# A change to a kernel

A Trainium2 kernel in raw Bass. Each change is traced through the code before it is run; then its result is given, and at the end why.

## The inputs

From the reference program:

~~~python
D_MODEL = 1024
BATCH = 1
SEQ = 256
DEPTH = 2
HGRN_HEADS = 4
HGRN_DIM = 128
HGRN_WIDTH = HGRN_HEADS * HGRN_DIM
RET_HEADS = 4
RET_DIM = 128
RET_WIDTH = RET_HEADS * RET_DIM
SWA_Q_HEADS = 8
SWA_KV_HEADS = 2
SWA_DIM = 64
SWA_Q_WIDTH = SWA_Q_HEADS * SWA_DIM
SWA_KV_WIDTH = SWA_KV_HEADS * SWA_DIM
WINDOW = 128
SWA_BLOCK = 128
N_BRANCHES = 3
CHUNK = 64
ROPE_THETA = 10000.0
N_MEM = 256
X_HEADS = 4
X_DIM = D_MODEL // X_HEADS
PEER_HEADS = 8
PEER_N_KEYS = 128
PEER_N_EXPERTS = PEER_N_KEYS * PEER_N_KEYS
PEER_TOPK = 16
PEER_QDIM = 256
PEER_HALF = PEER_QDIM // 2
PEER_TOK_BLOCK = 128
EPS = 1e-6
NEG_BIG = -1e30
TINY = 1e-30
IN_SIZES = (HGRN_WIDTH,) * 4 + (RET_WIDTH,) * 4 + (SWA_Q_WIDTH, SWA_KV_WIDTH, SWA_KV_WIDTH, N_BRANCHES * D_MODEL)
IN_COLS = int(sum(IN_SIZES))
IN_SPLITS = tuple(int(c) for c in np.cumsum(IN_SIZES)[:-1])
kernel_name = 'hybrid_hgrn2_retnet_swa_peer'
_drawn_inputs = setup_inputs
def setup_inputs(seed: int = 0) -> dict:
    key = jax.random.key(seed)
    ks = jax.random.split(key, 24)
    f32 = jnp.float32
    nrm = lambda k, shape, scale: jax.random.normal(k, shape, f32) * scale
    gain = lambda k, shape: 1.0 + 0.02 * jax.random.normal(k, shape, f32)
    offset = jax.random.randint(ks[2], (BATCH, 1), 0, 4096, dtype=jnp.int32)
    positions = offset + jnp.arange(SEQ, dtype=jnp.int32)[None, :]
    return {
        'x': nrm(ks[0], (BATCH, SEQ, D_MODEL), 1.0),
        'mem': nrm(ks[1], (BATCH, N_MEM, D_MODEL), 1.0),
        'positions': positions,
        'ln_mix': gain(ks[3], (DEPTH, D_MODEL)),
        'w_in': nrm(ks[4], (DEPTH, D_MODEL, IN_COLS), D_MODEL ** -0.5),
        'lb_param': nrm(ks[5], (DEPTH, HGRN_WIDTH), 1.0),
        'hgrn_norm': gain(ks[6], (DEPTH, HGRN_WIDTH)),
        'swa_sinks': nrm(ks[7], (DEPTH, SWA_Q_HEADS), 0.5),
        'w_br_hgrn': nrm(ks[8], (DEPTH, HGRN_WIDTH, D_MODEL), HGRN_WIDTH ** -0.5),
        'w_br_ret': nrm(ks[9], (DEPTH, RET_WIDTH, D_MODEL), RET_WIDTH ** -0.5),
        'w_br_swa': nrm(ks[10], (DEPTH, SWA_Q_WIDTH, D_MODEL), SWA_Q_WIDTH ** -0.5),
        'w_out': nrm(ks[11], (DEPTH, D_MODEL, D_MODEL), D_MODEL ** -0.5),
        'ln_xq': gain(ks[12], (DEPTH, D_MODEL)),
        'ln_xkv': gain(ks[13], (DEPTH, D_MODEL)),
        'w_xq': nrm(ks[14], (DEPTH, D_MODEL, D_MODEL), D_MODEL ** -0.5),
        'w_xk': nrm(ks[15], (DEPTH, D_MODEL, D_MODEL), D_MODEL ** -0.5),
        'w_xv': nrm(ks[16], (DEPTH, D_MODEL, D_MODEL), D_MODEL ** -0.5),
        'w_xo': nrm(ks[17], (DEPTH, D_MODEL, D_MODEL), D_MODEL ** -0.5),
        'ln_ffn': gain(ks[18], (DEPTH, D_MODEL)),
        'peer_wq': nrm(ks[19], (DEPTH, D_MODEL, PEER_HEADS * PEER_QDIM), D_MODEL ** -0.5),
        'peer_keys': nrm(ks[20], (DEPTH, 2, PEER_HEADS, PEER_N_KEYS, PEER_HALF), PEER_HALF ** -0.5),
        'peer_u': nrm(ks[21], (DEPTH, PEER_N_EXPERTS, D_MODEL), D_MODEL ** -0.5),
        'peer_v': nrm(ks[22], (DEPTH, PEER_N_EXPERTS, D_MODEL), PEER_HEADS ** -0.5),
        'ln_final': gain(ks[23], (D_MODEL,)),
    }
def setup_inputs(seed=0):
    import zlib
    import numpy as np
    out = dict(_drawn_inputs(seed))
    spreads = {}
    factors = {'swa_sinks': 4.165, 'ln_xq': 3.651, 'ln_xkv': 3.042, 'ln_final': 2.904}
    for name, (base, spread) in spreads.items():
        noise = np.random.default_rng([zlib.crc32(name.encode()), seed]).standard_normal(out[name].shape)
        drawn = base * np.exp(spread * noise) if base else spread * noise
        out[name] = jnp.asarray(drawn.astype(out[name].dtype))
    for name, factor in factors.items():
        out[name] = (out[name] * factor).astype(out[name].dtype)
    return out
~~~

## The kernel

This version passes the check below. Parts that the changes do not touch are left out, as marked.

~~~python
from contextlib import ExitStack
import numpy as np
import concourse.bass as bass
from concourse import mybir
ALU = mybir.AluOpType
ACT = mybir.ActivationFunctionType
AX = mybir.AxisListType
F32 = mybir.dt.float32
F32R = mybir.dt.float32r
BF16 = mybir.dt.bfloat16
I32 = mybir.dt.int32
U32 = mybir.dt.uint32
# ... lines 13 to 21 left out
HEADS = 4
# ... lines 23 to 28 left out
SLOTS = 4
# ... lines 30 to 42 left out
G_RQ, G_RK, G_RV, G_RG, G_SQ, G_SKV, G_HF, G_HQ, G_HI, G_HG = range(10)
# ... lines 44 to 53 left out
GROUPS = G_TAIL + N_TAIL
T_RQ, T_RV, T_RG, T_SQ, T_SKV, T_HF, T_HQ, T_HI, T_HG, T_GATE = 0, 8, 10, 14, 18, 20, 24, 28, 30, 34
# ... lines 56 to 101 left out
def build(nc, a):
    ctx = ExitStack()
    with ctx:
# ... lines 105 to 107 left out
        def sem(name):
            if name not in sems:
                sems[name] = ctx.enter_context(nc.semaphore(name))
            return sems[name]
# ... lines 112 to 115 left out
        h_r = sb("h_r", [P, 2, KC, T], F32R)
# ... lines 117 to 161 left out
        hf = part(7680, HEADS, T)
        hq = part(8704, HEADS, T)
        hi = part(9728, NT, 512)
        hg = part(10752, HEADS, T)
        wqk = part(11776, 5, T)
# ... lines 167 to 180 left out
        rrms = rq
# ... lines 182 to 235 left out
        hr = [h_r[:, 0], h_r[:, 1]]
# ... lines 237 to 257 left out
        def pview(b, banks, pattern, **k):
            return bank[:, b:b + banks, :].rearrange("p b n -> p (b n)").rearrange(pattern, **k)
        def tile_out(n):
            return bank[:, 4 + n % 2, 0:T]
        cum_p = pview(0, 2, "p n -> p n")
        span_p = pview(6, 2, "p n -> p n")
# ... lines 264 to 275 left out
        def wide_out(n):
            return bank[:, 4 + n % 2, :].rearrange("p (u t) -> p u t", u=2)
        def table_out(parity):
            return pview(6 - 4 * parity, 2, "p (t u b) -> p t u b", t=BATCH, u=2)
# ... lines 280 to 288 left out
        def used(eng, g, s):
            eng.wait_ge(sem(f"slot{s}_used"), g + 2)
        block = ctx.enter_context(nc.Block())
        @block.sync
        def _(sp):
# ... lines 294 to 313 left out
            for dst, src in ((freq[:, :], a["c_freq"]), (ident[:, :], a["c_ident"]), (iota_f[:, :], a["c_iota"])):
                sp.dma_start(dst, src).then_inc(sem("consts"), 16)
# ... lines 316 to 387 left out
        def _(pe):
# ... lines 389 to 407 left out
            for l in range(DEPTH):
                def ev(name, n=1, per=1):
                    pe.wait_ge(sem(name), l * per + n)
# ... lines 411 to 414 left out
                def bank_free(n):
                    pe.wait_ge(sem("bank_free"), l * TILES + n + 1)
                def all_free(n):
                    pe.wait_ge(sem("bank_free"), l * TILES + n + 2)
# ... lines 419 to 424 left out
                def feature_tile(g, s, n, src, norm=None, pairs=None, parts=None, out=None):
                    wait_tile(g, s)
                    bank_free(n)
# ... lines 428 to 443 left out
                def wide_tile(g, s, n, src, pairs=None):
                    wait_tile(g, s)
                    bank_free(n)
                    for k in range(KC):
# ... lines 448 to 450 left out
                        pe.matmul(wide_out(s), hi, src[:, :, k, :], start=(k == 0), stop=False)
                        m = pe.matmul(tile_out(s), lo, src[:, 0, k, :], start=False, stop=(k == KC - 1))
                    m.then_inc(sem(f"slot{s}_used"), 1)
                def token_group(g, n, src):
                    for s in range(SLOTS):
                        wait_tile(g, s)
                        for t in range(NT):
                            if s == 0:
                                bank_free(n + t)
# ... lines 460 to 467 left out
                def group(g, n, tile, src):
                    for s in range(SLOTS):
                        tile(g, s, n + s, src)
                def groups(g0, count, n0, tile, src):
                    settle()
                    with pe.Fori(0, count) as i:
                        group(g0 + i, n0 + i * SLOTS, tile, src)
                def first_chunks(tiles, chunks, high, low):
# ... lines 476 to 478 left out
                    both = [(t, k) for t in tiles for k in chunks]
# ... lines 480 to 491 left out
                bank_free(T_RQ + 1)
# ... lines 493 to 502 left out
                feature_tile(G_RQ, 2, T_RQ + 1, u_r, out=early_out(2))
                folded_pairs(l)
                pe.wait_ge(sem("consts"), N_CONST)
                feature_tile(G_RQ, 3, T_RQ + 1, u_r, out=early_out(3))
                for s in range(SLOTS):
                    feature_tile(G_RQ + 1, s, T_RQ + SLOTS + (s if s > 1 else s - 2), u_r)
                ev("p_ready", SLOTS, 3 * SLOTS)
                ev("rope_tables", 32, 32)
                token_group(G_RV, T_RV, hr)
                group(G_RG, T_RG, feature_tile, hr)
                ev("ret_roped")
                for pair in range(HEADS // 2):
                    for cols, keys_at, queries_at in ((slice(0, 2 * P), slice(0, P), slice(0, T)),
                                                      (slice(2 * P, 3 * P), slice(P, T), slice(P, T))):
                        for part_of in range(2):
                            for side in range(2):
                                rows = slice(side * RET_HALF, (side + 1) * RET_HALF)
# ... lines 520 to 526 stand in the diff
                    wait_tile(G_SKV, s)
                    pe.sem_inc(sem(f"slot{s}_used"), 1)
                def retained(hd):
                    return [st[:, hd, n * P:(n + 1) * P] for n in range(3)]
                def recurrent(hd):
                    return st_own[:, NT * hd, :], st_across[:, hd, :], st_own[:, NT * hd + 1, :]
                def weighted(values, scores, out0):
                    for hd in range(HEADS):
                        o = pview(out0, 2, "p (h t) -> p h t", h=HEADS)[:, hd, :]
                        v = values[:, :, hd * P:(hd + 1) * P]
                        first, across, second = scores(hd)
                        pe.matmul(o[:, 0:P], v[:, 0, :], first, start=True, stop=True)
                        pe.matmul(o[:, P:T], v[:, 0, :], across, start=True, stop=False)
                        m = pe.matmul(o[:, P:T], v[:, 1, :], second, start=False, stop=True)
                    return m
                ev("ret_decayed")
                weighted(rv, retained, 6).then_inc(sem("ret_summed"), 1)
                all_free(T_HF)
                for j in range(2):
                    pe.matmul(bank[:, j, :], rot[:, :], wqk[:, 2 * j:2 * j + 2, :], start=True, stop=True)
                pe.matmul(bank[:, 2, 0:T], rot[:, :], wqk[:, 4, :], start=True, stop=True
                          ).then_inc(sem("win_rotated"), 1)
# ... lines 549 to 561 stand in the diff
                            for half in range(2):
                                p0 = half * SWA_DIM
                                q = wqk[p0:p0 + SWA_DIM, 2 * r + j, t * P:(t + 1) * P]
                                k = wqk[p0:p0 + SWA_DIM, 4, 0:(t + 1) * P]
                                m = pe.matmul(bank[:, 2 * j + half, cols], q, k, start=True, stop=True)
                    m.then_inc(sem("win_scored"), 1)
                def window_turn(half):
                    ev("win_probs", half + 1, 2)
                    for j in range(4):
                        for n in range(3):
                            m = pe.transpose(bank[:, j, n * P:(n + 1) * P], wp[:, j, n * P:(n + 1) * P], ident[:, :])
                    m.then_inc(sem("win_turned"), 1)
                def window_values(r):
                    ev("win_turned_out", r + 1, 2)
                    for j in range(2):
# ... lines 577 to 586 left out
                token_group(G_HI, T_HI, hr)
# ... lines 588 to 590 left out
                feature_tile(G_HG, 0, T_HG, hr)
                window_turn(0)
                for s in range(1, SLOTS):
                    feature_tile(G_HG, s, T_HG + s, hr)
# ... lines 595 to 598 left out
                group(G_GATE, T_GATE, feature_tile, hr)
                for s in (0, 1):
                    feature_tile(G_GATE + 1, s, T_GATE + 4 + s, hr)
                feature_tile(G_GATE + 1, 2, T_GATE + 6, hr)
                window_turn(1)
                feature_tile(G_GATE + 1, 3, T_GATE + 7, hr)
# ... lines 605 to 630 left out
                def level_across():
                    ev("level_ready", 9, 9)
                    for hd in range(HEADS):
                        m = pe.matmul(bank[:, 2, hd * P:(hd + 1) * P], left[:, hd * T:hd * T + P],
                                      right[:, hd * T + P:(hd + 1) * T], start=True, stop=True)
                    m.then_inc(sem("level_scored"), 1)
                level_own()
                for q in range(12):
                    feature_tile(G_GATE + 2 + q // SLOTS, q % SLOTS, T_GATE + 8 + q, hr)
# ... lines 640 to 647 left out
                def branch_group(b):
# ... lines 649 to 651 left out
                    for s in range(SLOTS):
                        wait_tile(G_BR[b], s)
                        bank_free(T_BR[b] + s)
# ... lines 655 to 664 left out
                group(G_LATE, T_LATE, feature_tile, hr)
# ... lines 666 to 670 left out
                with pe.Fori(0, 2) as i:
                    for s in range(SLOTS):
                        wide_tile(G_OUT + i, s, T_OUT + i * SLOTS + s, h_r, pairs=None if s else "mixed_low")
                ev("mn_low", KC, KC)
                for s in range(SLOTS):
                    if s == 2:
                        folded_sum(l * 2)
                    wide_tile(G_XK, s, T_XK + s, wide_r)
                group(G_XK + 1, T_XK + 4, wide_tile, wide_r)
                ev("p_ready", 2 * SLOTS, 3 * SLOTS)
                groups(G_XQ, 2, T_XQ, wide_tile, h_r)
                xs = four.rearrange("p b (c m) -> p (b c) m", c=2)
                for hd in range(XH):
                    all_free(T_XQ + 2 * hd + 2)
                    for t in range(NT):
                        for c in range(2):
                            m = pe.matmul(xs[:, hd * 2 + t, :], xq[:, hd * 2 + c, t * P:(t + 1) * P],
                                          kT[:, hd * 2 + c, :], start=(c == 0), stop=(c == 1))
# ... lines 689 to 692 left out
                for hd in range(XH):
                    for t in range(NT):
                        for c in range(2):
                            m = pe.transpose(xt[:, hd, c, t * P:(t + 1) * P],
                                             xp[:, hd * 2 + t, c * P:(c + 1) * P], ident[:, :])
# ... lines 698 to 709 left out
                with pe.Fori(0, 2) as i:
                    for s in range(SLOTS):
                        wide_tile(G_XO + i, s, T_XO + i * SLOTS + s, wide_r, pairs=None if s else "xo_low")
                def key_scores(i, r):
                    pe.wait_ge(sem("bank_free"), l * TILES + T_WQ + (i * 2 + r + 1) * SLOTS + 2)
# ... lines 715 to 724 left out
                for i in range(2):
                    for r in range(2):
                        for k in range(SLOTS):
                            first = (i, r) == (0, 0)
                            feature_tile(G_WQ + i * 2 + r, k, T_WQ + (i * 2 + r) * SLOTS + k, v_r if first else hr,
# ... lines 730 to 736 left out
                def up(g, s, b, parity):
                    wait_tile(g, s)
                    pe.wait_ge(sem("up_free"), l * NK + b + 1)
                    for k in range(KC):
                        m = product3(tile_out(parity), weights(s, k), [v[:, k, :] for v in hr], k == 0, k == KC - 1)
                    m.then_inc(sem(f"slot{s}_used"), 1)
                def up_wide(g, s, b, parity):
                    wait_tile(g, s)
                    pe.wait_ge(sem("up_free"), l * NK + b + 1)
                    for k in range(KC):
                        hi, lo = weights(s, k)
                        pe.matmul(wide_out(parity), hi, h_r[:, :, k, :], start=(k == 0), stop=False)
                        m = pe.matmul(tile_out(parity), lo, hr[0][:, k, :], start=False, stop=(k == KC - 1))
# ... lines 750 to 754 left out
                bank_free(T_WQ + 4 * SLOTS)
# ... lines 756 to 841 left out
        def _(act):
            def high_part(g, s):
                loaded(act, g, s)
                act.activation(w_hi[:, s, :], ring[:, s, :], ACT.Copy).then_inc(sem(f"high{s}"), 1)
            act.sem_inc(sem("bank_free"), 2)
# ... lines 847 to 861 left out
            def unscaled_high(b, gain):
                for k in (2 * b, 2 * b + 1):
                    act.activation(u_r[0][:, k, :], x[:, k, :], ACT.Copy, scale=gain[:, k:k + 1]).then_inc(sem("u_high"), 1)
            def half_high(s, half):
                act.wait_ge(sem(f"slot{s}_loaded" if half else f"front{s}_loaded"), 16)
                cols = slice(half * 512, half * 512 + 512)
                act.activation(w_hi[:, s, cols], ring[:, s, cols], ACT.Copy).then_inc(sem(f"high{s}" if half else "front_high"), 1)
# ... lines 869 to 885 left out
            for l in range(DEPTH):
                def ev(name, n=1, per=1):
                    act.wait_ge(sem(name), l * per + n)
                def copied(n):
                    act.wait_ge(sem("bank_free"), l * TILES + n + 2)
                def split_next(g, s):
                    used(act, l * GROUPS + g, s)
                    high_part(l * GROUPS + g + 1, s)
                def parts(src, dst, made, at, per, done):
                    ev(made, at, per)
                    act.activation(dst, src, ACT.Copy).then_inc(sem(done), 1)
                def pair_high(n, b):
                    parts(pair_of(b), hr[0][:, 2 * b:2 * b + 2, :], "p_made", n * SLOTS + b + 1, 3 * SLOTS, "p_high")
                for dst, src in ((posi, a["pos"].partition_broadcast(P).rearrange("p a t -> p (a t)")), (rot, a["c_rot"])):
                    act.dma_start(dst, src).then_inc(sem("rope_tables"), 16)
# ... lines 901 to 908 left out
                for t in range(2 * SLOTS):
                    if t >= SLOTS:
                        split_next(G_RQ + 1, t - SLOTS)
                    else:
                        pair_high(0, t)
                    if t == SLOTS:
                        for dst, src in ((decay, a["c_decay"]), (level_mask, a["c_level"]), (window, a["c_window"])):
                            act.dma_start(dst, src).then_inc(sem("tables"), 16)
                        act.dma_start(mem, a["mem"]).then_inc(sem("mem_loaded"), 16)
                def evac(g, s, dst):
                    used(act, l * GROUPS + g, s)
                    act.activation(dst, tile_out(s).rearrange("p (a t) -> p a t", a=dst.shape[1]), ACT.Copy
                                   ).then_inc(sem("bank_free"), 1)
                    high_part(l * GROUPS + g + 1, s)
                def evac_low(g, s, dst):
# ... lines 924 to 929 stand in the diff
                def evac_groups(g0, count, out):
                    with act.Fori(0, count) as i:
                        evac_group(g0 + i, out, i * SLOTS)
                def pass_group(g):
                    for s in range(SLOTS):
                        split_next(g, s)
                def by_feature(dst):
                    return lambda n: dst[:, bass.ds(n, 1), :]
                def token_half(t, g, n, dst):
                    if t == 0:
                        ev("token_half", n + 1, PAIRS)
                    else:
                        used(act, l * GROUPS + g, SLOTS - 1)
                    act.activation(dst(t), bank[:, 4 + t, :], ACT.Copy).then_inc(sem("bank_free"), 1)
                    if t:
                        high_part(l * GROUPS + g + 1, SLOTS - 1)
                def token_halves(g, n, dst):
                    for t in range(NT):
                        token_half(t, g, n, dst)
                ev("angles", 2, 4)
                act.activation(ret_sin, sinb[:, 0, :], ACT.Sin).then_inc(sem("trig"), 1)
                act.activation(ret_cos, cosb[:, 0, :], ACT.Sin).then_inc(sem("trig"), 1)
                for s in range(SLOTS - 1):
                    split_next(G_RV, s)
                token_halves(G_RV, P_RV, lambda t: rv[:, t, :])
                evac_group(G_RG, by_feature(rg))
                ev("angles", 4, 4)
                act.activation(sinb[:, 1, :], sinb[:, 1, :], ACT.Sin).then_inc(sem("trig"), 1)
# ... lines 958 to 967 stand in the diff
                split_next(G_SKV, 3)
                ev("ret_summed")
                ro = pview(6, 2, "p (h t) -> p h t", h=HEADS)
# ... lines 971 to 981 stand in the diff
                        for t, (c0, c1) in enumerate(((0, P), (P, 3 * P))):
                            c = j * 2 + t
                            act.activation(wp[:, j, c0:c1], wp[:, j, c0:c1], ACT.Exp, bias=negm[:, c:c + 1],
                                           accum_out=rsum[:, c:c + 1]).then_inc(sem("win_exp"), 1)
                    if 3 in heads:
                        act.activation(sink_w, esink[:, :], ACT.Exp).then_inc(sem("win_exp"), 1)
                def window_turned(half):
                    ev("win_turned", half + 1, 2)
                    act.activation(wpt, bank[:, 0:4, 0:3 * P], ACT.Copy).then_inc(sem("win_turned_out"), 1)
                def window_out(r):
                    ev("win_summed", r + 1, 2)
                    act.activation(branch_r[0][:, 1, 2 * r:2 * r + 2, :],
                                   bank[:, 6 + r, :].rearrange("p (h t) -> p h t", h=2), ACT.Copy
                                   ).then_inc(sem("branch_high"), 1)
                parts(rrms, branch_r[0][:, 0, :, :], "ret_out", 1, 1, "branch_high")
                def gate_out(q):
                    evac(G_GATE + q // SLOTS, q % SLOTS, gates[:, q:q + 1, :])
# ... lines 999 to 1004 stand in the diff
                copied(T_HI)
                for dst, src, scale in ((cum, hf, 1.0), (kin, hf, -1.0), (qin, hq, 1.0)):
                    if scale == 1.0 and src is hq:
                        evac(G_HG, 0, by_feature(hg)(0))
                    act.activation(dst, src.rearrange("p h t -> p (h t)"), ACT.Sigmoid, scale=scale
                                   ).then_inc(sem("hgrn_sig"), 1)
                if l == 0:
                    act.wait_ge(sem("mem_summed"), 1)
                    act.activation(minv[:, :], bank[:, 6, 0:T], ACT.Sqrt, bias=eps[:, :], scale=1.0 / D
                                   ).then_inc(sem("mem_rooted"), 1)
                window_turned(0)
                for s in range(1, SLOTS):
                    evac(G_HG, s, by_feature(hg)(s))
                window_out(0)
# ... lines 1019 to 1041 left out
                copied(T_BR[0])
                def scores_across():
                    ev("level_scored", 9, 9)
                    act.activation(st_across, bank[:, 2, :].rearrange("p (h t) -> p h t", h=HEADS), ACT.Copy
# ... lines 1046 to 1062 left out
                copied(T_LATE + SLOTS)
# ... lines 1064 to 1071 left out
                for s in range(SLOTS):
                    split_next(G_BR2, s)
                    parts(mixed_end[s], hr[0][:, 2 * s:2 * s + 2, :], "mixed_ready", SLOTS + s + 1,
                          2 * SLOTS, "mixed_high")
                def square_of(k, n):
                    act.wait_ge(sem("bank_free"), l * TILES + n + k + 3)
                    act.activation(square[:, k, :] if k else fold, x[:, k, :], ACT.Square).then_inc(sem("squared"), 1)
                for k in range(KC):
                    if k < SLOTS:
                        if k == 0:
                            ev("mem_scaled")
                        for c in (2 * k, 2 * k + 1):
                            act.activation(mn_r[0][:, c, :], mem[:, c, :], ACT.Copy,
# ... lines 1085 to 1087 left out
                evac_low(G_XK, 0, by_feature(kT)(0))
                evac_low(G_XK, 1, by_feature(kT)(1))
                take_root(l * 3 + 1)
                evac_low(G_XK, 2, by_feature(kT)(2))
                for b in range(SLOTS):
                    pair_high(1, b)
                    if b == 0:
                        evac_low(G_XK, 3, by_feature(kT)(3))
                    if b == 2:
                        evac_low(G_XK + 1, 0, by_feature(kT)(4))
                act.dma_start(keys, a["keys"][bass.ds(l, 1)].rearrange("a p g n -> (a p) g n")
                              ).then_inc(sem("keys_loaded"), 16)
                for s in range(1, SLOTS):
                    evac_low(G_XK + 1, s, by_feature(kT)(SLOTS + s))
                with act.Fori(0, 2) as i:
                    for s in range(SLOTS):
                        evac_low(G_XQ + i, s, by_feature(xq)(i * SLOTS + s))
# ... lines 1105 to 1114 left out
                for hd in range(XH):
                    ev("x_turned", hd + 1, XH)
                    act.activation(xpt[:, hd], bank[:, hd, :].rearrange("p (c t) -> p c t", c=2), ACT.Copy
# ... lines 1118 to 1123 left out
                for i in range(2):
                    for s in range(SLOTS):
                        split_next(G_XO + i, s)
                        k = i * SLOTS + s
                        act.wait_ge(sem("bank_free"), l * TILES + T_XO + k + 3)
                        act.activation(v_r[0][:, k, :], x[:, k, :], ACT.Copy, scale=small[:, gains["ffn"] + k:gains["ffn"] + k + 1]
# ... lines 1130 to 1135 left out
                def scores_out(i, r):
                    act.wait_ge(sem("keys_scored"), l * 4 + i * 2 + r + 1)
                    act.wait_ge(sem("keys_read"), l * 4 + i * 2 + r + 1)
                    act.activation(kscore[:, r], bank[:, 2 * r:2 * r + 2, :].rearrange("p t (k n) -> p t k n", k=SLOTS),
                                   ACT.Copy).then_inc(sem("keys_out"), 1)
                for i in range(2):
                    if i:
                        evac(G_WQ + 2, 0, by_feature(pq)(0))
                        scores_out(0, 1)
                        for k in range(1, SLOTS):
                            evac(G_WQ + 2, k, by_feature(pq)(k))
                    for k in range(SLOTS):
                        evac(G_WQ + i * 2 + 1, k, by_feature(pq)(SLOTS + k))
# ... lines 1149 to 1151 left out
                def gelu(g, s, parity, slot):
                    used(act, l * GROUPS + g, s)
# ... lines 1154 to 1156 left out
                    high_part(l * GROUPS + g + 1, s)
# ... lines 1158 to 1165 left out
                for t in range(NT):
                    ev("sel_turned", t + 1, 2)
                    act.activation(w_head_r[:, t * P:(t + 1) * P], bank[:, t, 2 * P:3 * P], ACT.Copy)
                    act.activation(col2[:, t * P:(t + 1) * P], bank[:, t, P:2 * P], ACT.Copy
# ... lines 1170 to 1172 left out
                def spread_out(j, parity, chunk, at):
                    act.wait_ge(sem("spread"), l * BATCHES + j + 3)
                    act.activation(chunk[:, :, at:at + BATCH], table_out(parity).rearrange("p t u b -> p u b t")[:, 0], ACT.Copy
# ... lines 1176 to 1197 left out
                def gated_high(m, parity):
                    act.wait_ge(sem("multiplied"), l * NK + m + 1)
                    act.activation(gated_r[0][:, parity, :], product, ACT.Copy
                                   ).then_inc(sem("gated_high"), 1)
                def up_low(i, r):
                    used(act, l * GROUPS + G_MAIN + i, 2 * r)
                    act.activation(low_half[:, r, :], wide_out(r)[:, 1, :], ACT.Copy).then_inc(sem("up_low"), 1)
                    high_part(l * GROUPS + G_MAIN + i + 1, 2 * r)
# ... lines 1206 to 1236 left out
                def y_out(t, half):
                    act.activation(y_rows[:, t, half * 512:(half + 1) * 512], bank[:, 2 * t + half, :], ACT.Copy
                                   ).then_inc(sem(f"y_out{t}{half}"), 1)
                if l + 1 == DEPTH:
# ... lines 1241 to 1252 left out
                    for s in range(SLOTS):
                        used(act, l * GROUPS + GROUPS - 1, s)
# ... lines 1255 to 1261 left out
                    act.activation(y_rows[:, 1, 0:512], square[:, 0:2, :].rearrange("p k t -> p (k t)"), ACT.Copy,
# ... lines 1263 to 1268 left out
                for s in range(SLOTS):
                    used(act, l * GROUPS + GROUPS - 1, s)
# ... lines 1271 to 1279 left out
        def _(dve):
            chained = [0]
            def link(ins):
                chained[0] += 1
                ins.then_inc(sem("setup_chain"), 1)
                dve.wait_ge(sem("setup_chain"), chained[0])
# ... lines 1286 to 1320 left out
            def fold_pair(l, b):
# ... lines 1322 to 1325 left out
                dve.tensor_tensor(o, o, square[:, 2 * b:2 * b + 2, :], ALU.add).then_inc(sem("folded"), 1)
# ... lines 1327 to 1330 left out
            def invert(n):
                dve.wait_ge(sem("rooted"), n + 1)
                dve.reciprocal(rinv[:, :], rinv[:, :]).then_inc(sem("inverted"), 1)
                dve.wait_ge(sem("inverted"), n + 1)
            chained = [0]
            for l in range(DEPTH):
                def link(ins):
                    chained[0] += 1
                    ins.then_inc(sem("chain"), 1)
                    dve.wait_ge(sem("chain"), chained[0])
                def ev(name, n=1, per=1):
                    dve.wait_ge(sem(name), l * per + n)
                def settle():
                    dve.sem_inc(sem("settled"), 1)
                def out_of_banks(n):
                    dve.wait_ge(sem("bank_free"), l * TILES + n + 2)
                def low_of(dst, src, hi, high, at, per, done):
                    ev(high, at, per)
                    dve.tensor_tensor(dst, src, hi, ALU.subtract).then_inc(sem(done), 1)
# ... lines 1350 to 1356 left out
                def angle(n, dst, quarter, between=None):
                    link(dve.tensor_scalar(turn, ang, 1 / two_pi, quarter, ALU.mult, ALU.add))
                    link(dve.tensor_scalar(turn, turn, magic, None, ALU.add))
                    link(dve.tensor_scalar(turn, turn, magic, None, ALU.subtract))
                    if between:
                        between()
                    link(dve.scalar_tensor_tensor(red, turn, -c1, ang, ALU.mult, ALU.add))
                    link(dve.scalar_tensor_tensor(red, turn, -c2, red, ALU.mult, ALU.add))
                    link(dve.scalar_tensor_tensor(red, turn, -c3, red, ALU.mult, ALU.add))
                    link(dve.tensor_scalar(red_p, red, quarter * two_pi, pi, ALU.add, ALU.min))
                    dve.tensor_scalar(dst[:, n, :], red_p, -pi, None, ALU.max).then_inc(sem("angles"), 1)
                    ev("angles", 2 * n + (1 if quarter == 0 else 2), 4)
                def scaled_evac(g, s, dst, src=None):
                    used(dve, l * GROUPS + g, s)
                    dve.tensor_tensor(dst, tile_out(s) if src is None else src, rinv[:, :], ALU.mult
                                      ).then_inc(sem("bank_free"), 1)
# ... lines 1373 to 1381 left out
                def pair_low(n, b):
                    low_of(hr[1][:, 2 * b:2 * b + 2, :], pair_of(b), hr[0][:, 2 * b:2 * b + 2, :], "p_high",
# ... lines 1384 to 1389 left out
                first_evac(1)
                scaled_pair(1, gain["mix"])
                first_evac(2)
                pair_low(0, 0)
                scaled_pair(2, gain["mix"])
                first_evac(3)
                pair_low(0, 1)
                out_of_banks(T_RQ + SLOTS)
                scaled_pair(3, gain["mix"])
                first_evac(4)
                pair_low(0, 2)
                ev("rope_tables", 32, 32)
                link(dve.tensor_copy(posf, posi))
                link(dve.tensor_scalar(ang, posf, freq[:, 0:1], None, ALU.mult))
                first_evac(5)
# ... lines 1405 to 1413 stand in the diff
                    crossed = pview(2, 2, "p (s j t) -> p s j t", s=2, j=2)
                    for s in range(2):
                        ins = dve.tensor_tensor(crossed[:, s], halves_of[:, :, 1 - s, :], bc(ret_sin, 1, 2), ALU.mult)
                    link(ins)
                    link(dve.tensor_tensor(v, v, bc(ret_cos, 1, HEADS), ALU.mult))
                    dve.tensor_tensor(halves_of[:, :, 0, :], halves_of[:, :, 0, :], crossed[:, 0], ALU.subtract)
                    return dve.tensor_tensor(halves_of[:, :, 1, :], halves_of[:, :, 1, :], crossed[:, 1], ALU.add)
                out_of_banks(T_RV)
                ev("trig", 2, 4)
                link(rope_halves(rq))
                rope_halves(rk).then_inc(sem("ret_roped"), 1)
                link(dve.tensor_scalar(ang, posf, freq[:, 1:2], None, ALU.mult))
                angle(1, sinb, 0.0)
                angle(1, cosb, 0.25)
                if l == 0:
                    dve.wait_ge(sem("lb_exp"), 1)
                    link(dve.tensor_copy(top, lbp[:, 0, :]))
                    for d in range(1, DEPTH):
                        link(dve.tensor_tensor(top, top, lbp[:, d, :], ALU.add))
                    link(dve.reciprocal(top, top))
                    for d in range(DEPTH):
                        link(dve.tensor_tensor(lbp[:, d, :], lbp[:, d, :], top, ALU.mult))
                    link(dve.tensor_copy(lower_all[:, 0, :], lbp[:, 0, :]))
                    for d in range(1, DEPTH):
                        link(dve.tensor_tensor(lower_all[:, d, :], lower_all[:, d - 1, :], lbp[:, d, :], ALU.add))
                    for d in range(DEPTH):
                        link(dve.tensor_tensor(lower_all[:, d, :], lower_all[:, d, :], lbp[:, 0, :], ALU.subtract))
                link(dve.tensor_copy(low[:, :], lower_all[:, bass.ds(l, 1), :].rearrange("p a n -> p (a n)")))
                link(dve.tensor_scalar(oml[:, :], low[:, :], -1.0, 1.0, ALU.mult, ALU.add))
                ev("ret_sig")
                link(dve.tensor_tensor(rgs, rgs, rg, ALU.mult))
                ev("ret_scored")
                out_of_banks(T_SQ)
                ev("tables", 48, 48)
                dve.tensor_tensor(st, bank[:, 0:4, 0:3 * P], decay, ALU.mult).then_inc(sem("ret_decayed"), 1)
                if l == 0:
                    dve.wait_ge(sem("mem_squared"), 1)
                    for step, n in enumerate((4, 2, 1)):
# ... lines 1452 to 1464 stand in the diff
                mx2 = top_w.rearrange("p (j t) -> p j t", t=2)
                def window_low(r):
                    low_of(branch_r[1][:, 1, 2 * r:2 * r + 2, :], bank[:, 6 + r, :].rearrange("p (h t) -> p h t", h=2),
                           branch_r[0][:, 1, 2 * r:2 * r + 2, :], "branch_high", 2 + r, 4, "branch_low")
                def window_softmax(half, between=None):
                    ev("win_scored", half + 1, 2)
                    link(dve.scalar_tensor_tensor(wp, bank[:, 0:4, 0:3 * P], SWA_DIM ** -0.5, bc(window, 1, 4),
                                                  ALU.mult, ALU.add))
                    link(dve.tensor_reduce(mx2[:, :, 0], wp[:, :, 0:P], AX.X, ALU.max))
                    link(dve.tensor_reduce(mx2[:, :, 1], wp[:, :, P:3 * P], AX.X, ALU.max))
                    sk = bc(sink[:, half * 4:half * 4 + 4], 2, 2)
                    link(dve.tensor_tensor(mx2, mx2, sk, ALU.max))
                    link(dve.tensor_tensor(esink[:, :].rearrange("p (j t) -> p j t", t=2), sk, mx2, ALU.subtract))
                    dve.tensor_scalar(negm[:, :], top_w, -1.0, None, ALU.mult).then_inc(sem("win_max"), 1)
                    if between:
                        between()
                    ev("win_exp", 9 * (half + 1), 18)
                    link(dve.tensor_tensor(sum_w, rsum[:, :], sink_w, ALU.add))
                    link(dve.reciprocal(sum_w, sum_w))
# ... lines 1484 to 1491 left out
                for hd in range(HEADS):
                    dve.tensor_scalar(c3d[:, hd, :], c3d[:, hd, :], oml[:, hd:hd + 1], low[:, hd:hd + 1],
                                      ALU.mult, ALU.add)
                    link(dve.tensor_scalar(k3d[:, hd, :], k3d[:, hd, :], oml[:, hd:hd + 1], None, ALU.mult))
# ... lines 1496 to 1498 left out
                link(dve.scalar_tensor_tensor(qin, hq.rearrange("p h t -> p (h t)"), P ** -0.5, qin, ALU.mult, ALU.mult))
# ... lines 1500 to 1505 left out
                def log_sums():
                    ev("log_forget")
                    link(dve.scalar_tensor_tensor(cum, small_f, float(-60 * np.log(2.0) / 2.0 ** 60), cum,
                                                  ALU.mult, ALU.add))
# ... lines 1510 to 1518 left out
                def sums_of(m):
                    c = halves(cum if m == 1 else cum_p, m)
                    end = c[:, :, 0, 0] if m == 1 else ends[:, 0:2 * T // m]
                    link(dve.tensor_tensor(halves(cum_p, m)[:, :, 1, :], c[:, :, 1, :], bc(end, 2, m), ALU.add))
# ... lines 1523 to 1548 left out
                if l == 0:
                    dve.wait_ge(sem("mem_rooted"), 1)
                    link(dve.reciprocal(minv[:, :], minv[:, :]))
# ... lines 1552 to 1575 left out
                def low_mixed(s):
                    low_of(hr[1][:, 2 * s:2 * s + 2, :], mixed_end[s], hr[0][:, 2 * s:2 * s + 2, :],
                           "mixed_high", s + 1, SLOTS, "mixed_low")
                def gate_branch(b, tiles=range(SLOTS)):
                    g0 = GATES_OF[b]
                    ev("gates_ready", b + 1, 3)
                    for s in tiles:
                        used(dve, l * GROUPS + G_BR[b], s)
# ... lines 1584 to 1586 left out
                        if b == 0:
                            dve.tensor_tensor(o, y, g, ALU.mult).then_inc(sem("bank_free"), 1)
                        else:
                            dve.tensor_tensor(g, y, g, ALU.mult).then_inc(sem("bank_free"), 1)
# ... lines 1591 to 1593 left out
                            dve.tensor_tensor(mixed_end[s], mixed_end[s] if b == 2 else o, g, ALU.add).then_inc(sem("mixed_ready"), 1)
# ... lines 1595 to 1599 left out
                for hd in range(HEADS):
                    ins = dve.tensor_scalar(hgs[:, hd, :], hgs[:, hd, :], hgain[:, hd:hd + 1], None, ALU.mult)
                link(ins)
                ev("hgrn_squared")
                summed = pview(6, 2, "p (h t) -> p h t", h=HEADS)
# ... lines 1605 to 1609 left out
                link(dve.reciprocal(rinv[:, :], rinv[:, :]))
# ... lines 1611 to 1617 left out
                def fold_tile(n, k):
# ... lines 1619 to 1621 left out
                    dve.tensor_tensor(fold if k < KC - 1 else square[:, 0, :], fold, square[:, k, :], ALU.add
                                      ).then_inc(sem("tile_added" if k < KC - 1 else "tiles_folded"), 1)
                settle()
                def add_wide(g, k):
                    used(dve, l * GROUPS + g + k // SLOTS, k % SLOTS)
                    o = x[:, k, :]
                    link(dve.tensor_tensor(o, o, wide_out(k)[:, 1], ALU.add))
                    dve.tensor_tensor(o, o, tile_out(k), ALU.add).then_inc(sem("bank_free"), 1)
# ... lines 1630 to 1639 left out
                def add_low(n, dst):
                    ev("low_out", n + 1, 2 * KC)
                    k = n % KC
                    dve.tensor_tensor(dst[:, k, :], tile_out(k), dst[:, k, :], ALU.add).then_inc(sem("bank_free"), 1)
# ... lines 1644 to 1666 left out
                link(dve.reciprocal(rsum[:, :], rsum[:, :]))
# ... lines 1668 to 1723 left out
                for t in range(NT):
                    dve.tensor_copy(idx_p, idx[:, t])
                    link(dve.tensor_copy(best_p, best[:, t]))
                    for c0, i0, i1, j1 in ((0, 0, HEAD, TOPK), (HEAD * TOPK, HEAD, TOPK, HEAD)):
                        ins = dve.tensor_tensor(
                            cand[:, :, c0:c0 + (i1 - i0) * j1].rearrange("p h (i j) -> p h i j", j=j1),
                            bc(best_p[:, :, 0, i0:i1], 3, j1), bc(best[:, t, :, 1, 0:j1], 2, i1 - i0), ALU.add)
                    link(ins)
                    top16([(cbest[:, t, hd], cidx[:, hd], cand[:, hd], candw[:, hd]) for hd in range(PH)])
# ... lines 1733 to 1742 left out
                    link(dve.scalar_tensor_tensor(place[:, 0, :], place_p[:, 1, :], float(HEAD - TOPK), place[:, 2, :],
                                                  ALU.add, ALU.max))
                    link(dve.tensor_scalar(place_p[:, 2, :], place[:, 0, :], float(HEAD), float(HEAD * (TOPK - HEAD)),
                                           ALU.mult, ALU.add))
# ... lines 1747 to 1749 left out
                    for side in range(2):
# ... lines 1751 to 1753 left out
                        link(dve.tensor_reduce(sel[:, t, side, :], hot, AX.X, ALU.add))
                        if t == NT - 1:
                            if side == 0:
                                ev("cand_exp")
                                link(dve.tensor_reduce(gsum, cbest, AX.X, ALU.add))
                                link(dve.reciprocal(top_p, gsum.rearrange("p t h -> p (t h)")))
# ... lines 1760 to 1774 left out
                def spread_out(i, j, parity):
# ... lines 1776 to 1779 left out
                    dve.tensor_tensor(chunk, chunk, table[:, 1], ALU.add).then_inc(sem("spread_free"), 1)
# ... lines 1781 to 1819 left out
                def add_up(n, r):
                    dve.wait_ge(sem("up_low"), l * (NK - AHEAD) + n + 1)
                    dve.tensor_tensor(tile_out(r), tile_out(r), low_half[:, r, :], ALU.add).then_inc(sem("up_whole"), 1)
                def main(i, first, last):
                    for r in range(16):
                        n, g = i * 16 + r, G_MAIN + i * 8 + r // 2
                        used(dve, l * GROUPS + g - 1 + r % 2, 3 - 2 * (r % 2))
# ... lines 1827 to 1838 left out
                def tail(i, last):
                    for r in range(16):
                        s, g = r % 4, G_TAIL + i * 4 + r // 4
                        n = NK - AHEAD + i * 16 + r
                        if not (last and r == 15):
                            used(dve, l * GROUPS + g - (s == 0), (s - 1) % 4)
# ... lines 1845 to 1856 left out
                if l + 1 == DEPTH:
# ... lines 1858 to 1863 left out
                    link(dve.reciprocal(mx[:, 0:1], mx[:, 0:1]))
# ... lines 1865 to 1870 left out
                    dve.reciprocal(mx[:, 1:2], mx[:, 1:2]).then_inc(sem("row_scale"), 1)
# ... lines 1872 to 1879 left out
                def add_y(b):
                    ev("y_turned", b + 1, 4)
                    o = x[:, 2 * b:2 * b + 2, :]
                    dve.tensor_tensor(o, o, turned(b).rearrange("p (c t) -> p c t", c=2), ALU.add
# ... lines 1884 to 1894 left out
def kernel(x, mem, positions, ln_mix, w_in, lb_param, hgrn_norm, swa_sinks, w_br_hgrn, w_br_ret, w_br_swa, w_out,
# ... lines 1896 to 1902 left out
    def tiles(w):
# ... lines 1904 to 1912 left out
    for l in range(DEPTH):
# ... lines 1914 to 1917 left out
        hq, hf, hi, hg, rq, rk, rv, rg, sq, sk, sv, gl = np.split(w, np.cumsum([512] * 9 + [P, P]), axis=1)
        gl = np.roll(gl, -D, axis=1)
        late = (GATES_OF[2] + SLOTS) * P
        for g, part in ((G_RQ, rq[:, halves]), (G_RK, rk[:, halves]), (G_RG, rg), (G_SQ, sq[:, pair]), (G_HF, hf), (G_HQ, hq),
                        (G_HG, hg), (G_GATE, gl[:, :late]), (G_LATE, gl[:, late:]), (G_XK, w_xk[l]), (G_OUT, w_out[l]),
                        (G_XQ, w_xq[l]), (G_XO, w_xo[l]), (G_WQ, peer_wq[l])):
            put(g, tiles(np.asarray(part)))
        for g, part in ((G_RV, rv), (G_HI, hi), (G_XV, w_xv[l])):
            put(g, token_tiles(np.asarray(part)))
        for s, part in enumerate((sv, sk, sk, sk)):
            put(G_SKV, tiles(part), s)
        for b, part in enumerate((w_br_ret[l], np.asarray(w_br_swa[l])[pair], w_br_hgrn[l])):
            t = tiles(np.asarray(part)).reshape(4, 2, P, 512).transpose(0, 2, 1, 3).reshape(4, P, D)
# ... lines 1931 to 1962 left out
~~~

## The check

Each version is built for the chip and then run in the instruction-level simulator with its race detector on. The run must end, and the outputs must be finite and agree with the reference within bounds. A version can fail by a data race, a semaphore race, a deadlock, NaN or inf, wrong values, a read of memory that it has not written, or a refusal by the build. The simulator fills memory that was never written with NaN and refuses most reads of bytes that still belong to an earlier tile. The race detector takes semaphore waits and drains, with what follows from them, as order. Queue order serves between TensorE's matmuls and transposes, except in the row-tile case below; on another engine it does not order a compute instruction's write after an earlier compute instruction's read, whatever the distance. It also counts as data races, when nothing orders them, two engines on one PSUM bank and 32-partition quadrant, reads included; two matmuls from different row tiles of one tiling mode into one bank and quadrant; and two Pool instructions in which different Q7 cores both read or both write the same 16 partitions, the cores being counted from each operand's start partition. A wait on an engine's compute instruction covers its earlier compute instructions. Most reads of SBUF or PSUM bytes last written under another tensor's name are refused, padding included.

## Change 1, to the kernel above

~~~diff
--- before.py
+++ after.py
@@ -520,7 +520,7 @@
                                 m = pe.matmul(bank[:, 2 * pair + side, cols], rk[rows, 2 * pair + part_of, keys_at],
                                               rq[rows, 2 * pair + part_of, queries_at], start=(part_of == 0), stop=(part_of == 1))
                 m.then_inc(sem("ret_scored"), 1)
-                group(G_SQ, T_SQ, feature_tile, hr)
+                group(G_SQ, T_SQ, wide_tile, h_r)
                 for s in range(2):
                     feature_tile(G_SKV, s, T_SKV + s, hr)
                 for s in range(2, SLOTS):
@@ -549,13 +549,13 @@
                 for t in range(NT):
                     m = pe.transpose(bank[:, 3, t * P:(t + 1) * P], sv_cols[:, t * P:(t + 1) * P], ident[:, :])
                 m.then_inc(sem("sv_turned"), 1)
-                group(G_HF, T_HF, feature_tile, hr)
+                group(G_HF, T_HF, wide_tile, h_r)
                 ev("win_roped")
                 ev("ret_squared")
                 for j in range(2):
                     m = pe.matmul(bank[:, j, :], ones[:, :], rtmp[:, 2 * j:2 * j + 2, :], start=True, stop=True)
                 m.then_inc(sem("ret_normsum"), 1)
-                group(G_HQ, T_HQ, feature_tile, hr)
+                group(G_HQ, T_HQ, wide_tile, h_r)
                 def window_scores(r):
                     for j in range(2):
                         for t, cols in enumerate((slice(0, P), slice(P, 3 * P))):
@@ -924,6 +924,13 @@
                     used(act, l * GROUPS + g, s)
                     act.activation(dst, wide_out(s)[:, 1:2, :], ACT.Copy).then_inc(sem("low_out"), 1)
                     high_part(l * GROUPS + g + 1, s)
+                def evac_half(g, s, dst):
+                    used(act, l * GROUPS + g, s)
+                    act.activation(dst, wide_out(s)[:, 1:2, :], ACT.Copy).then_inc(sem("half_out"), 1)
+                    high_part(l * GROUPS + g + 1, s)
+                def evac_halves(g, out):
+                    for s in range(SLOTS):
+                        evac_half(g, s, out(s))
                 def evac_group(g, out, n0=0):
                     for s in range(SLOTS):
                         evac(g, s, out(n0 + s))
@@ -958,10 +965,11 @@
                 act.activation(cosb[:, 1, :], cosb[:, 1, :], ACT.Sin).then_inc(sem("trig"), 1)
                 copied(T_SQ)
                 act.activation(rgs, rg, ACT.Sigmoid).then_inc(sem("ret_sig"), 1)
-                evac_group(G_SQ, by_feature(wqk))
+                evac_halves(G_SQ, by_feature(wqk))
                 if l == 0:
                     act.wait_ge(sem("mem_loaded"), 16)
                     act.activation(square, mem, ACT.Square).then_inc(sem("mem_squared"), 1)
+                copied(T_SKV)
                 evac(G_SKV, 0, sv_cols.rearrange("p (a t) -> p a t", a=1))
                 evac(G_SKV, 1, wqk[:, 4:5, :])
                 split_next(G_SKV, 2)
@@ -971,11 +979,11 @@
                 act.activation(rtmp, ro, ACT.Square).then_inc(sem("ret_squared"), 1)
                 ev("sv_turned")
                 act.activation(wv, bank[:, 3, 0:2 * P].rearrange("p (t n) -> p t n", t=NT), ACT.Copy).then_inc(sem("sv_out"), 1)
-                evac_group(G_HF, by_feature(hf))
+                evac_halves(G_HF, by_feature(hf))
                 ev("ret_normsum")
                 act.activation(rrms, pview(0, 2, "p (h t) -> p h t", h=HEADS), ACT.Sqrt, bias=eps[:, :],
                                scale=1.0 / P).then_inc(sem("ret_rooted"), 1)
-                evac_group(G_HQ, by_feature(hq))
+                evac_halves(G_HQ, by_feature(hq))
                 def window_exp(half, heads=range(4)):
                     ev("win_max", half + 1, 2)
                     for j in heads:
@@ -999,6 +1007,7 @@
                 split_next(G_HI, 0)
                 window_exp(0)
                 split_next(G_HI, 1)
+                copied(T_HI)
                 token_half(0, G_HI, P_HI, lambda t: hi[:, t, :])
                 split_next(G_HI, 2)
                 token_half(1, G_HI, P_HI, lambda t: hi[:, t, :])
@@ -1405,9 +1414,14 @@
                 pair_low(0, 3)
                 angle(0, sinb, 0.0, lambda: first_evac(6))
                 angle(0, cosb, 0.25, lambda: first_evac(7))
-                def rope(dst, rotated, n, tiles):
+                def add_half(n, dst):
+                    s = n % SLOTS
+                    ev("half_out", n + 1, 3 * SLOTS)
+                    dve.tensor_tensor(dst[:, s, :], wide_out(s)[:, 0, :], dst[:, s, :], ALU.add).then_inc(sem("bank_free"), 1)
+                def rope(dst, rotated, n, tiles, between):
                     link(dve.tensor_tensor(rotated, rotated, bc(sinb[:, n, :], 1, tiles), ALU.mult))
                     link(dve.tensor_tensor(dst, dst, bc(cosb[:, n, :], 1, tiles), ALU.mult))
+                    between()
                     return dve.tensor_tensor(dst, dst, rotated, ALU.add)
                 def rope_halves(v):
                     halves_of = v.rearrange("p (j s) t -> p j s t", s=2)
@@ -1452,13 +1466,23 @@
                         dve.tensor_tensor(square[:, 0:n, :], square[:, 0:n, :], square[:, n:2 * n, :], ALU.add
                                           ).then_inc(sem("mem_folded"), 1)
                         dve.wait_ge(sem("mem_folded"), step + 1)
+                for s in range(SLOTS):
+                    add_half(s, wqk)
                 out_of_banks(T_HF)
                 ev("win_rotated")
                 ev("trig", 4, 4)
-                rope(wqk, pview(0, 3, "p (h t) -> p h t", h=6)[:, 0:5, :], 1, 5).then_inc(sem("win_roped"), 1)
+                rope(wqk, pview(0, 3, "p (h t) -> p h t", h=6)[:, 0:5, :], 1, 5,
+                     lambda: add_half(SLOTS, hf)).then_inc(sem("win_roped"), 1)
+                for s in range(1, SLOTS):
+                    add_half(SLOTS + s, hf)
                 ev("ret_rooted")
-                link(dve.reciprocal(rrms, rrms))
+                for hd in range(HEADS):
+                    link(dve.reciprocal(rrms[:, hd, :], rrms[:, hd, :]))
+                    if hd < 2:
+                        add_half(2 * SLOTS + hd, hq)
+                add_half(2 * SLOTS + 2, hq)
                 link(dve.tensor_tensor(rrms, rrms, pview(6, 2, "p (h t) -> p h t", h=HEADS), ALU.mult))
+                add_half(2 * SLOTS + 3, hq)
                 dve.tensor_tensor(rrms, rrms, rgs, ALU.mult).then_inc(sem("ret_out"), 1)
                 def retained_low():
                     low_of(branch_r[1][:, 0, :, :], rrms, branch_r[0][:, 0, :, :], "branch_high", 1, 4, "branch_low")
~~~

### Trace

1. The diff, hunk by hunk.
   - PE: `group(G_SQ, T_SQ, feature_tile, hr)` becomes `wide_tile, h_r`. It writes banks 4 and 5 at full width (512 columns).
   - PE: the same for G_HF (tiles 20 to 23) and G_HQ (tiles 24 to 27).
   - ACT: new `evac_half` and `evac_halves` copy the upper half of `wide_out(s)` into dst and increment the new semaphore `half_out`, not `bank_free`.
   - ACT: SQ uses `evac_halves` into `wqk`, and `copied(T_SKV)` is added after the `mem_squared` block.
   - ACT: HF and HQ use `evac_halves` into `hf` and `hq`.
   - ACT: `copied(T_HI)` is added before the first `token_half` of HI.
   - DVE: new `add_half(n, dst)` waits for `half_out`, adds the lower half of `wide_out(s)` and increments `bank_free`. `rope` takes a `between`.
   - DVE: four `add_half` for SQ are placed after the `l == 0` memory fold. HF's adds sit around the rope, and HQ's around the reciprocals, now split per head.

2. Shapes and legality. `wide_out(n)` is `bank[:, 4 + n % 2, :]` viewed as (u t) with u=2, so [P, 2, 256] fp32, exactly one 2 KiB bank. `evac_half` reads `[:, 1:2, :]`, shape [P, 1, 256]. The destination `dst[:, bass.ds(n, 1), :]` is [P, 1, 256] as well. `add_half` takes one PSUM input, `wide_out(s)[:, 0, :]`, and one SBUF input, `dst[:, s, :]`. The Trainium skill's PSUM page allows a VectorE instruction at most one tensor input from PSUM, and this has one. `wqk` has 5 tiles, of which 0 to 3 are used here; `hf` and `hq` have 4. Legal.

3. Does `wide_tile` produce the complete product? The hi weights multiply both halves of `h_r` over 512 columns with `start=(k == 0)`. The lo weights multiply `src[:, 0, k, :]` into `tile_out(s)`, columns 0 to 255, with `start=False`, stopping at the last k. The lower half therefore holds hi·hi plus lo·hi, the upper half hi·lo, and `add_half` sums them. One instruction writes all 512 columns at the start, so no stale bits survive. The arithmetic is complete.

4. Who writes dst before `add_half` reads it? ACT does, in `evac_half`, with `.then_inc(sem("half_out"), 1)`. `add_half(n)` waits for `l * 12 + n + 1`. SQ takes n = 0..3, HF 4..7, HQ 8..11: twelve increments a layer, matching `3 * SLOTS`. For l=0, n=0 the wait is 1; for n=5 it is 6; for l=1, n=11 it is 24. All half_out increments come from ACT, in order. The data dependency closes.

5. `bank_free` now has increments from ACT and DVE interleaved. Can a wait be met by the wrong one? SKV's ACT increments follow `copied(T_SKV)`, bank_free >= 20, which includes SQ's four DVE increments. DVE reaches HF's adds after `out_of_banks(T_HF)`, >= 22, which includes both SKV increments. HI's first ACT increment follows the added `copied(T_HI)`, >= 30, after HQ's fourth add. Each change of owner has a wait in front of it.

6. Does the new owner of SQ's `bank_free` allow progress? PE's gate is `bank_free(n)`: `l * TILES + n + 1`. ACT starts the count with `act.sem_inc(sem("bank_free"), 2)`. With tiles 0 to 13 out, the count is 16, which `copied(T_SQ)` and `out_of_banks(T_SQ)` also name. At l=0:
   - SQ s=0 is tile 14 and needs 15: passes, bank 4.
   - SQ s=1 is tile 15 and needs 16: passes, bank 5.
   - SQ s=2 is tile 16 and needs 17: tile 14 must have been freed.
   - SQ s=3 is tile 17 and needs 18.

   Only `add_half(0, wqk)` on DVE now provides the seventeenth count, because `evac_half` increments `half_out` alone. Where does DVE stand at that moment?

7. DVE order in layer 0: `ev("ret_scored")`, `out_of_banks(T_SQ)`, `ev("tables", 48, 48)`, the decay multiply with `ret_decayed`, then `if l == 0: dve.wait_ge(sem("mem_squared"), 1)`, three fold steps, and only afterwards `for s in range(SLOTS): add_half(s, wqk)`. So every SQ add comes after the wait for `mem_squared`.

8. Who increments `mem_squared`? ACT does: `act.activation(square, mem, ACT.Square).then_inc(sem("mem_squared"), 1)`. In ACT's printed order it follows `evac_halves(G_SQ, by_feature(wqk))`, which is four calls of `evac_half`. The call for s=2 begins with `used(act, l * GROUPS + g, 2)`, a wait on `slot2_used` for PE's `wide_tile(G_SQ, 2, ...)`.

9. Closing the chain for l=0. ACT finishes s=0 and s=1, taking `half_out` to 2, and waits for slot 2's use. PE issues that increment at the end of tile 16, and stands at `bank_free` >= 17 with the count at 16. DVE would make 17 in `add_half(0)`, and stands at `mem_squared` >= 1. ACT would make that after s=3. PE waits for DVE, DVE for ACT, ACT for PE.

10. Can some other printed line break the ring? Another early increment of `bank_free` would need a tile after 15, but SKV's evacuations follow the same ACT position and HF's adds follow on DVE. SKV's PE tiles come after SQ's on PE's own queue. The PE `sem_inc` for used slots covers SKV slots 2 and 3 only, after SQ. The HWDGE loads in `sp` cannot raise `bank_free`. `half_out` is already 2, so it is not the obstacle. Before the change, ACT itself raised `bank_free` at each SQ evacuation and depended on DVE for nothing there; the change moved that increment behind the DVE wait. The `if l == 0` guard does not help, since layer 0 runs first.

11. Remaining places, briefly. The HF path: PE tile 22 needs HF's first add, which DVE makes as `between` in `rope`, after `win_rotated`, issued earlier on PE. The HQ path: tile 26 needs `add_half(8)`, after `ret_rooted`, which ACT makes after HF's four halves; DVE's four HF adds come earlier than that wait. Those two close, unlike SQ.

12. Weighing. Values, shapes, written bytes and the handovers of `bank_free` hold. The ring of step 9 does not depend on timing: counts 17 and 1 are unreachable on every schedule in the first layer, before any HF or HQ access. The forecast is a stall in layer 0, with PE at SQ tile 16, ACT at slot 2's use, and DVE at `mem_squared`.

Verdict before the run: it deadlocks (chance of passing: 3 in 100).

### Result

The version deadlocked.

~~~text
DeadlockException: Deadlock detected!
simulate(): machine quiescent with 47 timeline(s) still parked — deadlock:
  core 0 I-12695: parked on SemWait { wait: SyncWait { sync_type: semaphore, id: 134, ant_name: Some("slot2_used"), wait_mode: sem_ge_imm, wait_value: Some(6), wait_reg: None }, receive_overhead_ns: 8 }
  core 0 I-1448: parked on SemWait { wait: SyncWait { sync_type: semaphore, id: 137, ant_name: Some("bank_free"), wait_mode: sem_ge_imm, wait_value: Some(17), wait_reg: None }, receive_overhead_ns: 29 }
[cut]
~~~

## Trying a fix

Step 9 found this fault: `slot2_used` at least 6 is ACT's wait with g = `G_SQ` = 4, and `bank_free` at least 17 is PE's gate for tile 16. DVE's wait on `mem_squared` is in the cut part. SQ's adds must precede that wait.

~~~diff
--- before.py
+++ after.py
@@ -1461,4 +1461,6 @@
                 ev("tables", 48, 48)
                 dve.tensor_tensor(st, bank[:, 0:4, 0:3 * P], decay, ALU.mult).then_inc(sem("ret_decayed"), 1)
+                for s in range(SLOTS):
+                    add_half(s, wqk)
                 if l == 0:
                     dve.wait_ge(sem("mem_squared"), 1)
@@ -1467,6 +1469,4 @@
                                           ).then_inc(sem("mem_folded"), 1)
                         dve.wait_ge(sem("mem_folded"), step + 1)
-                for s in range(SLOTS):
-                    add_half(s, wqk)
                 out_of_banks(T_HF)
                 ev("win_rotated")
~~~

DVE now supplies counts 17 to 20 needing only ACT's halves, so PE finishes SQ, ACT reaches `mem_squared` and the fold follows. `copied(T_SKV)` still sees 20, and every handover of `bank_free` keeps its wait. HF's and HQ's adds close by count. The main risk is an aliasing race in left-out lines over `wqk`, `hf` or `hq`, which the deadlock would have hidden; it seems small. Chance of passing: 88 in 100.

The patched version passed the check.

The pass confirms the ring and its cure in the simulator; the patched version was not run on a chip. The patch removes the dependence itself and keeps every wide tile. It gives up only the memory fold's place ahead of SQ's adds in layer 0. "DVE's wait on `mem_squared` is in the cut part" is an inference: the code puts DVE there, but no printed line of the message shows it.

## Why change 1 failed

The rule comes from the code: an increment that stands behind a wait cannot supply what that wait itself needs. Before the change ACT's own `evac` freed SQ's banks, so DVE's wait for the memory square was harmless. On a chip the Trainium skill's hang page lists unsatisfiable semaphore waits as a hang cause, so a run would hang too (not run).

The trace in hindsight. The forecast before the change's run was right, and steps 6 to 9 decided it. Step 6's words that `evac_half` increments `half_out` alone are loose, since its `high_part` call also raises `high{s}`, which leaves the ring as it is. Step 10's remark that the `sp` loads "cannot raise `bank_free`" rests on left-out lines, as does part of step 3, since three lines of `wide_tile` are omitted. The patched version kept the HF and HQ adds where they were, and its pass agrees with step 11.

To carry over. When a bank's release moves from one engine to another, list the waits that the new releasing engine meets before each release, and check that none needs, directly or through another engine, anything that can come only after the tiles which that release lets start.
